# A change to a kernel

A Trainium2 kernel in Tile. Each change is traced through the code before it is run; then its result is given, and at the end why.

## The inputs

From the reference program:

~~~python
D_MODEL = 2048
BATCH = 1
SEQ = 256
DEPTH = 2
HEAD_DIM = 128
GRID_W = 64
NA_HEADS = 8
NA_WIDTH = NA_HEADS * HEAD_DIM
NA_WIN_R = 8
NA_WIN_C = 16
WA_HEADS = 8
WA_KV_HEADS = 2
WA_WIDTH = WA_HEADS * HEAD_DIM
WA_KV_WIDTH = WA_KV_HEADS * HEAD_DIM
WA_WINDOW = 128
WA_BLOCK = 128
MIX_WIDTH = NA_WIDTH + WA_WIDTH
PROJ_SPLITS = (NA_WIDTH, NA_WIDTH, NA_WIDTH, WA_WIDTH, WA_KV_WIDTH, WA_KV_WIDTH)
PROJ_WIDTH = sum(PROJ_SPLITS)
D_FF = 5632
CONV_W = 3
ROPE_THETA = 10000.0
EPS = 1e-6
NEG = -1e30
kernel_name = "hybrid_na_swa_convffn_encoder"
_drawn_inputs = setup_inputs
def setup_inputs(seed: int = 0) -> dict:
    key = jax.random.key(seed)
    ks = jax.random.split(key, 20)
    f32 = jnp.float32
    nrm = lambda k, shp, sc: jax.random.normal(k, shp, f32) * sc
    centre = jnp.zeros((CONV_W, 1), f32).at[CONV_W // 2].set(1.0)
    return {
        "x": nrm(ks[0], (BATCH, SEQ, D_MODEL), 1.0),
        "positions": jnp.arange(SEQ, dtype=jnp.int32),
        "ln1_g": 1.0 + nrm(ks[1], (DEPTH, D_MODEL), 0.02),
        "w_in": nrm(ks[2], (DEPTH, D_MODEL, PROJ_WIDTH), D_MODEL ** -0.5),
        "qn_a": 1.0 + nrm(ks[3], (DEPTH, HEAD_DIM), 0.02),
        "kn_a": 1.0 + nrm(ks[4], (DEPTH, HEAD_DIM), 0.02),
        "rpb": nrm(ks[5], (DEPTH, NA_HEADS, 2 * NA_WIN_R - 1, 2 * NA_WIN_C - 1), 0.1),
        "qn_b": 1.0 + nrm(ks[6], (DEPTH, HEAD_DIM), 0.02),
        "kn_b": 1.0 + nrm(ks[7], (DEPTH, HEAD_DIM), 0.02),
        "sink": nrm(ks[8], (DEPTH, WA_HEADS), 0.5),
        "on_a": 1.0 + nrm(ks[9], (DEPTH, NA_WIDTH), 0.02),
        "on_b": 1.0 + nrm(ks[10], (DEPTH, WA_WIDTH), 0.02),
        "w_out": nrm(ks[11], (DEPTH, MIX_WIDTH, D_MODEL), 0.5 * MIX_WIDTH ** -0.5),
        "ln2_g": 1.0 + nrm(ks[12], (DEPTH, D_MODEL), 0.02),
        "w_up": nrm(ks[13], (DEPTH, D_MODEL, 2 * D_FF), D_MODEL ** -0.5),
        "conv_w": centre[None] + nrm(ks[14], (DEPTH, CONV_W, 2 * D_FF), 0.3),
        "conv_b": nrm(ks[15], (DEPTH, 2 * D_FF), 0.01),
        "w_down": nrm(ks[16], (DEPTH, D_FF, D_MODEL), 0.5 * D_FF ** -0.5),
    }
def setup_inputs(seed=0):
    import zlib
    import numpy as np
    out = dict(_drawn_inputs(seed))
    spreads = {}
    factors = {'ln1_g': 2.709,
     'qn_a': 8.0,
     'kn_a': 8.0,
     'qn_b': 7.474,
     'kn_b': 7.626,
     'sink': 8.0,
     'on_a': 5.636,
     'on_b': 5.418,
     'ln2_g': 4.459,
     'conv_b': 8.0}
    for name, (base, spread) in spreads.items():
        noise = np.random.default_rng([zlib.crc32(name.encode()), seed]).standard_normal(out[name].shape)
        drawn = base * np.exp(spread * noise) if base else spread * noise
        out[name] = __import__('jax').numpy.asarray(drawn.astype(out[name].dtype))
    for name, factor in factors.items():
        out[name] = (out[name] * factor).astype(out[name].dtype)
    return out
~~~

## The kernel

This version passes the check below.

~~~python
import math
from contextlib import ExitStack
import numpy as np
import concourse.bass as bass
import concourse.tile as tile
from concourse import mybir
from concourse._compat import with_exitstack
from concourse.masks import make_identity
F32 = mybir.dt.float32
F32R = mybir.dt.float32r
I32 = mybir.dt.int32
AF = mybir.ActivationFunctionType
ALU = mybir.AluOpType
AX = mybir.AxisListType
P = 128
L = 2
T = 256
TT = T // P
D = 2048
KD = D // P
HD = 128
NH = 8
GRID_W = 64
WIN_R = 8
WIN_C = 16
WINDOW = 128
FF = 5632
NF = FF // P
FG = 4
PART = 8
CHUNKS = (8, 8, 8, 8, 8, 4)
MIDS = 17
NB = 4
EPS = 1e-6
NEG = -1e30
JOBS = ("va0", "kvb", "qb0", "qb1", "ka0", "qa0", "qa1", "ka1", "va1")
NJ = len(JOBS)
KW = T // 2 + WIN_C // 2 * (T // GRID_W)
SCALE = 1.0 / math.sqrt(HD)
LOAD_AHEAD = 3
SPLIT_AHEAD = 4
AHEAD_PRIO = 40
SHIFT = 56
UP_AT = 56
WARM = 14
@with_exitstack
def encoder_kernel(
    ctx: ExitStack,
    tc: tile.TileContext,
    a: dict,
    out: bass.AP,
):
    nc = tc.nc
    const = ctx.enter_context(tc.tile_pool(name="const", bufs=1))
    wp = ctx.enter_context(tc.tile_pool(name="wp", bufs=2))
    act = ctx.enter_context(tc.tile_pool(name="act", bufs=1))
    work = ctx.enter_context(tc.tile_pool(name="work", bufs=2))
    psum = ctx.enter_context(tc.tile_pool(name="psum", bufs=4, space=bass.MemoryType.PSUM))
    def load_const(name, shape, src, dt=F32):
        t = const.tile(shape, dt, name=name)
        nc.sync.dma_start(out=t, in_=src)
        return t
    x = const.tile([P, TT, D], F32, name="x")
    const.tile([P, SHIFT], F32, name="shift")
    head = const.tile([P, 2 * L * KD + 2 * T], F32, name="head")
    ln_g = head[:, 0:2 * L * KD].rearrange("p (w l k) -> p w l k", w=2, l=L)
    ident = const.tile([P, P], F32, name="ident")
    make_identity(nc, ident)
    ones = const.tile([P, P], F32, name="ones")
    nc.vector.memset(ones, 1.0)
    halfpi = const.tile([P, 1], F32, name="halfpi")
    nc.vector.memset(halfpi, math.pi / 2)
    def mm(ps, lhsT, rhs, start, stop):
        nc.tensor.matmul(ps, lhsT, rhs, start=start, stop=stop, skip_group_check=True)
    def rsqrt(ps, inv_n, dst, tag):
        n = list(dst.shape)
        v = work.tile(n, F32, name="v_" + tag, bufs=1)
        nc.vector.tensor_scalar(v, ps, inv_n, EPS, op0=ALU.mult, op1=ALU.add)
        nc.vector.tensor_scalar(dst.bitcast(I32), v.bitcast(I32), -0.5, 1597463007.0,
                                op0=ALU.mult, op1=ALU.add)
        t = work.tile(n, F32, name="t_" + tag, bufs=1)
        for _ in range(3):
            nc.vector.scalar_tensor_tensor(t, dst, -0.5, dst, op0=ALU.mult, op1=ALU.mult)
            nc.vector.tensor_mul(t, t, v)
            nc.vector.scalar_tensor_tensor(dst, t, 1.5, dst, op0=ALU.add, op1=ALU.mult)
    def split(hi, lo, src, scale=None):
        if scale is None:
            high = nc.scalar.activation(hi, src, AF.Copy)
            nc.vector.tensor_sub(lo, src, hi.bitcast(F32))
        else:
            high = nc.scalar.activation(hi, src, AF.Copy, scale=scale)
            nc.vector.scalar_tensor_tensor(lo, src, scale, hi.bitcast(F32),
                                           op0=ALU.mult, op1=ALU.subtract)
        return high
    def add_square(acc, src, first):
        sq = acc if first else work.tile([P, T], F32, name="sq", bufs=2)
        nc.scalar.activation(sq, src, AF.Square)
        if not first:
            nc.gpsimd.tensor_add(acc, acc, sq)
    xs = {}
    st = {}
    def prep_x(l, which, k, src):
        xs[k] = act.tile([P, 2, T], F32R, name=f"xs{k}")
        split(xs[k][:, 0], xs[k][:, 1], src, ln_g[:, which, l, k:k + 1])
    def square_x(nb):
        if nb == 0:
            st["ss"] = act.tile([P, TT, NB], F32, name="ss_x")
        for tt in range(TT):
            sq = work.tile([P, 512], F32, name="sqx", bufs=1)
            nc.scalar.activation(sq, x[:, tt, nb * 512:(nb + 1) * 512], AF.Square,
                                 accum_out=st["ss"][:, tt, nb:nb + 1])
    def turn_x(l, which, nb):
        for k in range(4 * nb, 4 * nb + 4, 2):
            ps = psum.tile([P, 2, T], F32, name="S", bufs=2)
            for j in range(2):
                for tt in range(TT):
                    nc.tensor.transpose(ps[:, j, tt * P:(tt + 1) * P], x[:, tt, (k + j) * P:(k + j + 1) * P], ident)
            for j in range(2):
                prep_x(l, which, k + j, ps[:, j, :])
    def stat_x(which):
        v = work.tile([P, TT], F32, name="ssum", bufs=2)
        nc.vector.reduce_sum(v, st["ss"], axis=AX.X)
        st["r1"] = act.tile([P, TT], F32, name="r1")
        rsqrt(v, 1.0 / D, st["r1"], "c2")
        if which == 1:
            d = work.tile([P, 4, HD], F32, name="tq", bufs=2)
            for tt in range(TT):
                nc.vector.tensor_scalar(d[:, tt], ident, st["r1"][:, tt:tt + 1], None, op0=ALU.mult)
            ps = psum.tile([P, T], F32, name="pv", bufs=1)
            mm(ps, ones, d[:, 0:TT].rearrange("p t d -> p (t d)"), True, True)
            st["r2"] = act.tile([P, T], F32, name="acc_b")
            nc.scalar.activation(st["r2"], ps, AF.Copy)
    def stat_o(grp):
        ps = psum.tile([P, TT], F32, name="pv", bufs=1)
        for tt in range(TT):
            mm(ps[:, tt:tt + 1], acc_o[grp][:, tt * P:(tt + 1) * P], ones[:, 0:1], True, True)
        st["ro"] = act.tile([P, TT], F32, name="ro", bufs=2)
        rsqrt(ps, 1.0 / (NH * HD), st["ro"], "c2")
    rope = {}
    def rope_base():
        W = [P, TT, HD // 2]
        posf = const.tile([P, TT], F32, name="posf")
        nc.vector.tensor_copy(posf, par["pos"])
        tmp = work.tile([P, 4, HD], F32, name="tq", bufs=2)
        r, k1, k2, r1 = (tmp[:, i].rearrange("p (t d) -> p t d", t=TT) for i in range(4))
        for tt in range(TT):
            nc.vector.tensor_scalar(r[:, tt], par["inv"], posf[:, tt:tt + 1], None, op0=ALU.mult)
        pieces = []
        rest = 2 * math.pi
        from fractions import Fraction
        rest = Fraction(0x6487ED5110B4611A62633145C06E, 1 << 108)
        for _ in range(8):
            m, e = math.frexp(float(rest))
            piece = math.floor(m * 128) * 2.0 ** (e - 7)
            pieces.append(piece)
            rest -= Fraction(piece)
        i2p = 1.0 / (2 * math.pi)
        def nearest(dst, src, unit):
            magic = 1.5 * 2.0 ** 23 * unit
            nc.vector.tensor_scalar(dst, src, i2p, magic, op0=ALU.mult, op1=ALU.add)
            nc.vector.tensor_scalar(dst, dst, magic, None, op0=ALU.subtract)
        def less(dst, k, c):
            nc.vector.scalar_tensor_tensor(dst, k, -c, dst, op0=ALU.mult, op1=ALU.add)
        yield
        nearest(k1, r, 4096.0)
        nc.vector.tensor_copy(r1, r)
        for c in pieces[:5]:
            less(r1, k1, c)
        yield
        nearest(k2, r1, 1.0)
        for c in pieces:
            less(r, k1, c)
            less(r, k2, c)
            yield
        nearest(k1, r, 1.0)
        yield
        for c in pieces[:5]:
            less(r, k1, c)
        nc.vector.tensor_scalar(r, r, 3.1415925, -3.1415925, op0=ALU.min, op1=ALU.max)
        sin = const.tile(W, F32, name="sin")
        cos = const.tile(W, F32, name="cos")
        nc.scalar.activation(k2, r, AF.Abs)
        nc.scalar.activation(sin, r, AF.Sin)
        nc.scalar.activation(cos, k2, AF.Sin, scale=-1.0, bias=halfpi)
        rope["sin"], rope["cos"] = sin, cos
    def load_qk_g(l):
        par["qk_g"] = act.tile([P, 4, HD], F32, name="qk_g")
        nc.sync.dma_start(out=par["qk_g"], in_=a["qk_g"][l].partition_broadcast(P))
    def rope_tables(l):
        h = HD // 2
        for n, w, s in (("q", 2, SCALE), ("k", 3, 1.0)):
            ta = act.tile([P, TT, HD], F32, name=f"ta_{n}")
            tb = act.tile([P, TT, HD], F32, name=f"tb_{n}")
            for tt in range(TT):
                g1, g2 = par["qk_g"][:, w, 0:h], par["qk_g"][:, w, h:HD]
                for dst, tr, g, sg in ((ta[:, tt, 0:h], "cos", g1, s), (ta[:, tt, h:HD], "cos", g2, s),
                                       (tb[:, tt, 0:h], "sin", g2, -s), (tb[:, tt, h:HD], "sin", g1, s)):
                    nc.vector.scalar_tensor_tensor(dst, rope[tr][:, tt], sg, g, op0=ALU.mult, op1=ALU.mult)
            rope[n] = ta, tb
        gq = act.tile([P, HD], F32, name="gq")
        nc.vector.tensor_scalar(gq, par["qk_g"][:, 0], SCALE, None, op0=ALU.mult)
        rope["ga"] = gq, par["qk_g"][:, 1]
    qT, kT, V, acc_o = {}, {}, {}, {}
    os = {}
    def evac_v(ps, cols, key):
        v = act.tile([P, TT, len(range(*cols.indices(512)))], F32, name="v_" + key[0], bufs=1)
        for tt in range(TT):
            nc.scalar.activation(v[:, tt, :], ps[:, tt, cols], AF.Copy, scale=st["r1"][:, tt:tt + 1])
        V[key] = v
    def evac_qk(ps, nh, kind):
        n = nh * HD
        grp, isq = kind[1], kind[0] == "q"
        qn = []
        ss = work.tile([P, TT, 4], F32, name="ss", bufs=2)
        for tt in range(TT):
            q = work.tile([P, 4, HD], F32, name="qtok", bufs=3)[:, :nh, :]
            nc.scalar.activation(q, ps[:, tt, :n].rearrange("p (h d) -> p h d", h=nh), AF.Copy,
                                 scale=st["r1"][:, tt:tt + 1])
            sq = work.tile([P, 4, HD], F32, name="tq", bufs=2)[:, :nh, :]
            nc.scalar.activation(sq, q, AF.Square)
            nc.vector.reduce_sum(ss[:, tt, :nh], sq, axis=AX.X)
            qn.append(q)
        if nh < 4:
            ssv = work.tile([P, TT, nh], F32, name="ssk", bufs=1)
            nc.vector.tensor_copy(ssv, ss[:, :, :nh])
            ss = ssv
        r = work.tile([P, TT, nh], F32, name=f"r_qk{nh}", bufs=2)
        rsqrt(ss, 1.0 / HD, r, f"qk{nh}")
        for tt in range(TT):
            q = qn[tt]
            nc.vector.tensor_mul(q, q, r[:, tt, :, None].to_broadcast([P, nh, HD]))
            if grp == "a":
                g = rope["ga"][0 if isq else 1]
                nc.vector.tensor_mul(q, q, g[:, None, :].to_broadcast([P, nh, HD]))
            else:
                ta, tb = rope["q" if isq else "k"]
                h = HD // 2
                t = work.tile([P, 4, HD], F32, name="tq", bufs=2)[:, :nh, :]
                nc.vector.tensor_mul(t[:, :, 0:h], q[:, :, h:HD], tb[:, tt, None, 0:h].to_broadcast([P, nh, h]))
                nc.vector.tensor_mul(t[:, :, h:HD], q[:, :, 0:h], tb[:, tt, None, h:HD].to_broadcast([P, nh, h]))
                nc.vector.tensor_mul(q, q, ta[:, tt, None, :].to_broadcast([P, nh, HD]))
                nc.vector.tensor_add(q, q, t)
        return qn
    def transpose_qk(qn, nh, store, base, bufs, tag):
        for p in range(0, nh, 2):
            ps = psum.tile([P, 2, T], F32, name="tr", bufs=1)
            for j in range(2):
                for tt in range(TT):
                    nc.tensor.transpose(ps[:, j, tt * P:(tt + 1) * P], qn[tt][:, p + j, :], ident)
            t = act.tile([P, 2, T], F32, name=tag, bufs=bufs)
            nc.scalar.activation(t, ps, AF.Copy)
            for j in range(2):
                store[base + p + j] = t[:, j, :]
    sm = {}
    def load_bias(l, h):
        b = work.tile([P, TT, KW], F32, name="bias", bufs=2)
        nc.sync.dma_start(out=b, in_=a["bias"][l, h])
        sm["bias", h] = b
    def scores(l, grp, h):
        q = qT[grp, h]
        k = kT[grp, h if grp == "a" else h // 4]
        ps = psum.tile([P, TT, T], F32, name="S", bufs=2)
        if grp == "a":
            p = prob_a[h % len(prob_a)]
            b = sm.pop(("bias", h))
            keys = [slice(tt * (T - KW), tt * (T - KW) + KW) for tt in range(TT)]
            init = 3e38
        else:
            p = work.tile([P, TT, T], F32, name="prob", bufs=2)
            b = par["mask_b"]
            keys = [slice(0, T)] * TT
            init = par["nsink"][:, l * NH + h:l * NH + h + 1]
        n = keys[0].stop
        for tt in range(TT):
            mm(ps[:, tt, 0:n], q[:, tt * P:(tt + 1) * P], k[:, keys[tt]], True, True)
        nm = work.tile([P, TT], F32, name="nm", bufs=3)
        rs = work.tile([P, TT], F32, name="rs", bufs=3)
        for tt in range(TT):
            nc.vector.tensor_tensor_reduce(p[:, tt, keys[tt]], ps[:, tt, 0:n], b[:, tt, :], -1.0, init,
                                           ALU.add, ALU.min, nm[:, tt:tt + 1])
        for tt in range(TT):
            nc.scalar.activation(p[:, tt, keys[tt]], p[:, tt, keys[tt]], AF.Exp, scale=-1.0,
                                 bias=nm[:, tt:tt + 1], accum_out=rs[:, tt:tt + 1])
        if grp == "b":
            es = work.tile([P, TT], F32, name="es", bufs=2)
            nc.scalar.activation(es, nm, AF.Exp, bias=par["sink"][:, l * NH + h:l * NH + h + 1])
            nc.vector.tensor_add(rs, rs, es)
        nc.vector.reciprocal(rs, rs)
        for tt in range(TT):
            nc.vector.tensor_scalar(p[:, tt, keys[tt]], p[:, tt, keys[tt]], rs[:, tt:tt + 1], None, op0=ALU.mult)
        sm[grp, h] = p
    def transpose_p(grp, h):
        p = sm.pop((grp, h))
        ps = psum.tile([P, TT, T], F32, name="tr", bufs=1)
        t = work.tile([P, TT, T], F32, name="pT", bufs=4)
        if grp == "a":
            e = KW - P
            nc.tensor.transpose(ps[:, 0, 0:P], p[:, 0, 0:P], ident)
            mm(ps[:, 0, P:KW], p[:, 1, 0:P], ident[:, 0:e], True, True)
            mm(ps[:, 1, 0:e], p[:, 0, P:T], ident[:, P - e:P], True, True)
            nc.tensor.transpose(ps[:, 1, e:KW], p[:, 1, P:T], ident)
            nc.scalar.activation(t[:, :, 0:KW], ps[:, :, 0:KW], AF.Copy)
        else:
            for kt in range(TT):
                for tt in range(TT):
                    nc.tensor.transpose(ps[:, kt, tt * P:(tt + 1) * P], p[:, tt, kt * P:(kt + 1) * P], ident)
            nc.scalar.activation(t, ps, AF.Copy)
        sm["T", grp, h] = t
    def values(l, grp, h):
        t = sm.pop(("T", grp, h))
        ps = psum.tile([P, T], F32, name="pv", bufs=1)
        if grp == "a":
            v, c = V["a", h // 4], (h % 4) * HD
            mm(ps[:, 0:KW], v[:, 0, c:c + HD], t[:, 0, 0:KW], True, False)
            mm(ps[:, T - KW:T], v[:, 1, c:c + HD], t[:, 1, 0:KW], False, True)
        else:
            v, c = V["b", 0], (h // 4) * HD
            for kt in range(TT):
                mm(ps, v[:, kt, c:c + HD], t[:, kt, :], kt == 0, kt == TT - 1)
        g = 0 if grp == "a" else 1
        if h == 0:
            acc_o[grp] = act.tile([P, T], F32, name=f"acc_{grp}")
        k = g * NH + h
        os[k] = act.tile([P, 2, T], F32R, name="mid", bufs=MIDS)
        split(os[k][:, 0], os[k][:, 1], ps, par["on_g"][:, l, g, h:h + 1])
        add_square(acc_o[grp], ps, h == 0)
    quanta = []
    side = {}
    def at(q, f, *args, half=1):
        side.setdefault((q, half), []).append((f, args))
    def two(ps, w_h, w_l, mv, first, last):
        mm(ps, w_h, mv, first, False)
        mm(ps[:, 1], w_l, mv[:, 0], False, last)
    def three(ps, terms, hv, lv, first, last, apart=False):
        n = len(terms)
        order = [(x_part, w, tt) for x_part, w in ((0, hv), (1, hv), (0, lv)) for tt in range(TT)]
        if apart:
            order.sort(key=lambda o: o[2])
        for x_part, w, tt in order:
            for i, x2 in enumerate(terms):
                mm(ps[:, tt], x2[:, x_part, tt * P:(tt + 1) * P], w[:, i],
                   first and w is hv and x_part == 0 and i == 0, last and w is lv and i == n - 1)
    cur = {}
    def banks(key, first):
        if first:
            cur[key] = psum.tile([P, TT, 512], F32, name="mm", bufs=2)
        return cur[key]
    def q_win(l, j, u):
        def body(q, half, hi, lo):
            ps = banks("in", u == 0 and half == 0)
            hv, lv = (w.rearrange("p (k n) -> p k n", k=2) for w in (hi, lo))
            k = 4 * u + 2 * half
            three(ps, (xs[k], xs[k + 1]), hv, lv, k == 0, k == KD - 2)
            if half == 0:
                return
            if u == 0 and j == 0 and l > 0:
                load_qk_g(l)
            if u == 2 and j == 1:
                rope_tables(l)
            if u == 3:
                if l == 0 and j == 0:
                    at(q + 4, done_win, q, l, j, ps, half=0)
                else:
                    done_win(q, l, j, ps)
        return body
    def done_win(q, l, j, ps):
        name = JOBS[j]
        if name == "kvb":
            evac_v(ps, slice(256, 512), ("b", 0))
            qn = evac_qk(ps, 2, "kb")
            at(q + 5, transpose_qk, qn, 2, _Keyed(kT, "b"), 0, 1, "kTb")
        elif name[0] == "v":
            g = int(name[2])
            evac_v(ps, slice(0, 512), ("a", g))
        else:
            g = int(name[2])
            grp = name[1]
            qn = evac_qk(ps, 4, name[:2])
            at(q + 3, transpose_qk, qn, 4, _Keyed(qT if name[0] == "q" else kT, grp), 4 * g,
               3 if name[0] == "q" else 2, name[0] + "T")
            if name in ("qb0", "qb1", "qa0", "ka1"):
                for i in range(4):
                    h = 4 * g + i
                    s = q + 4 + i
                    if grp == "a":
                        at(s - 3, load_bias, l, h)
                    at(s, scores, l, grp, h, half=0)
                    at(s + 2, transpose_p, grp, h)
                    at(s + 4, values, l, grp, h)
    def add_x(nb, ps, r=None):
        xv = x[:, :, nb * 512:(nb + 1) * 512]
        if r is None and not isinstance(ps, _Both):
            nc.vector.tensor_add(xv, xv, ps)
        elif r is None:
            for tt in range(TT):
                nc.vector.tensor_add(xv[:, tt], xv[:, tt], ps[:, tt])
        else:
            for tt in range(TT):
                nc.vector.scalar_tensor_tensor(xv[:, tt], ps[:, tt], r[:, tt:tt + 1], xv[:, tt],
                                               op0=ALU.mult, op1=ALU.add)
    def q_wout(l, grp, nb, u):
        def body(q, half, hi, lo):
            g = 0 if grp == "a" else 1
            ps = banks("out", u == 0 and half == 0)
            hv, lv = (w.rearrange("p (k n) -> p k n", k=2) for w in (hi, lo))
            h = 4 * u + 2 * half
            three(ps, (os[g * NH + h], os[g * NH + h + 1]), hv, lv, h == 0, h == NH - 2)
            if nb == 0 and u == 0 and half == 1:
                stat_o(grp)
            if u == 1 and half == 1:
                if grp == "b":
                    add_x(nb, ps, st["ro"])
                else:
                    whole_x(q, l, 1, nb, ps, st["ro"])
        return body
    def whole_x(q, l, which, nb, ps, r=None, after=(1, 0)):
        with tc.high_priority(offset=4 * AHEAD_PRIO if nb == NB - 1 else 0):
            add_x(nb, ps, r)
        at(q + after[0], square_x, nb, half=after[1])
        at(q + after[0], turn_x, l, which, nb, half=after[1])
        if nb == NB - 1:
            at(q + 1, stat_x, which)
    gs = {}
    def q_up(l, f, u):
        def body(q, half, hi, lo):
            if u == 0 and half == 0:
                cur["up"] = psum.tile([P, 2, 2, T], F32, name="mm", bufs=2)
            ps = cur["up"]
            hv, lv = (w.rearrange("p (k j n) -> p k j n", k=4, j=2) for w in (hi, lo))
            for j in range(2):
                for kk in range(4):
                    k = 8 * u + 4 * half + kk
                    two(ps[:, j], hv[:, kk, j], lv[:, kk, j], xs[k], k == 0, k == KD - 1)
            if u == 1 and half == 1:
                with tc.high_priority(offset=4 * AHEAD_PRIO if f == NF - 1 else 0):
                    glu(l, f, ps)
        return body
    def glu(l, f, ps):
        ux = halo[f % 2]
        r = T // GRID_W
        t = work.tile([P, 2, T], F32, name="prob", bufs=2)
        nc.scalar.activation(t, ps[:, :, 0], AF.Copy)
        nc.vector.tensor_add(t, t, ps[:, :, 1])
        nc.vector.tensor_mul(ux[:, :, r:r + T], t, st["r2"][:, None, :].to_broadcast([P, 2, T]))
        nc.gpsimd.tensor_copy(ux[:, :, 1:r], ux[:, :, T:T + r - 1])
        nc.gpsimd.tensor_copy(ux[:, :, T + r:T + 2 * r - 1], ux[:, :, r + 1:2 * r])
        y = work.tile([P, 2, T], F32, name="pT", bufs=4)
        for j in range(2):
            c = j * NF + f
            w0, w1, w2, b = (par["conv"][:, l, i, c:c + 1] for i in range(4))
            nc.scalar.activation(y[:, j, :], ux[:, j, r:r + T], AF.Identity, scale=w1, bias=b)
            for w, o in ((w0, 0), (w2, 2 * r)):
                nc.vector.scalar_tensor_tensor(y[:, j, :], ux[:, j, o:o + T], w, y[:, j, :],
                                               op0=ALU.mult, op1=ALU.add)
        nc.scalar.activation(t[:, 0, :], y[:, 0, :], AF.Silu)
        m = work.tile([P, T], F32, name="bias", bufs=2)
        st["m"] = nc.vector.tensor_mul(m, t[:, 0, :], y[:, 1, :])
        gs[f] = act.tile([P, 2, T], F32R, name="mid", bufs=MIDS)
        split(gs[f][:, 0], gs[f][:, 1], m)
        ms[f] = m
        if f % 2 and f < NF // PART * PART:
            sums_mid(f // 2, ms.pop(f - 1), ms.pop(f))
    ms, ss = {}, {}
    def sums_mid(p, m1, m2):
        a, b = slice(0, P), slice(P, T)
        v = work.tile([P, 4, HD], F32, name="tq", bufs=2)
        nc.vector.tensor_add(v[:, 0], m1[:, b], m2[:, b])
        nc.vector.tensor_sub(v[:, 1], v[:, 0], m1[:, a])
        nc.vector.tensor_sub(v[:, 2], m1[:, a], m1[:, b])
        nc.vector.tensor_sub(v[:, 3], m2[:, a], v[:, 1])
        for i in range(2):
            t = act.tile([P, 2, T], F32R, name="mid", bufs=MIDS)
            split(t[:, 0], t[:, 1], v[:, 2 * i:2 * i + 2].rearrange("p j n -> p (j n)"))
            for j in range(2):
                ss[p, 2 * i + j] = t[:, :, j * P:(j + 1) * P]
    def q_seven(l, c, i):
        f = sum(CHUNKS[:c]) + 2 * i
        p = f // 2
        a, b = slice(0, P), slice(P, T)
        def body(q, part, hi, lo):
            if i == 0 and part == 0:
                t = psum.tile([P, 2, 512], F32, name="mm", bufs=2)
                ps = {1: t[:, 0], 6: t[:, 1]}
                for n, name, k in ((5, "S", 2), (7, "S", 2), (3, "tr", 1), (4, "pv", 1)):
                    ps[n] = psum.tile([P, 512], F32, name=name, bufs=k)
                cur["seven"] = ps
            ps = cur["seven"]
            hv, lv = (w.rearrange("p (k n) -> p k n", k=2) for w in (hi, lo))
            todo = (((3, ss[p, 3]), (1, gs[f][:, :, a])),
                    ((7, ss[p, 2]), (5, ss[p, 0])),
                    ((4, gs[f + 1][:, :, b]), (6, ss[p, 1])))[part]
            for j, (n, x2) in enumerate(todo):
                for x_part, w in ((0, hv), (1, hv), (0, lv)):
                    mm(ps[n], x2[:, x_part], w[:, j], i == 0 and x_part == 0 and w is hv,
                       i == PART // 2 - 1 and w is lv)
            if i == PART // 2 - 1 and part == 2:
                with tc.high_priority(offset=AHEAD_PRIO):
                    add_seven(ps)
        return body
    def add_seven(ps):
        t = work.tile([P, 512], F32, name="sqx", bufs=1)
        x11, x12 = x[:, 0, 0:512], x[:, 0, 512:1024]
        x21, x_2, x2_ = x[:, 1, 0:512], x[:, :, 512:1024], x[:, 1, 0:1024].rearrange("p (j n) -> p j n", j=2)
        both = lambda v: v[:, None, :].to_broadcast([P, 2, 512])
        nc.vector.tensor_add(x11, x11, ps[1])
        nc.scalar.activation(t, ps[1], AF.Copy)
        nc.vector.tensor_add(t, t, ps[6])
        nc.vector.tensor_add(x12, x12, t)
        nc.vector.tensor_add(x12, x12, ps[3])
        nc.vector.tensor_add(x_2, x_2, both(ps[5]))
        nc.vector.tensor_add(t, t, ps[7])
        nc.vector.tensor_add(x2_, x2_, both(t))
        nc.vector.tensor_sub(x21, x21, ps[4])
    def q_plain(l, c):
        f0 = sum(CHUNKS[:c])
        def body(q, half, hi, lo):
            if half == 0:
                cur["dn"] = psum.tile([P, TT, 512], F32, name="mm", bufs=2)
            ps = cur["dn"][:, 0]
            hv, lv = (w.rearrange("p (k n) -> p k n", k=2) for w in (hi, lo))
            for x_part, w in ((0, hv), (1, hv), (0, lv)):
                for i in range(2):
                    mm(ps, gs[f0 + 4 * half + 2 * i + 1][:, x_part, 0:P], w[:, i],
                       half == 0 and i == 0 and x_part == 0 and w is hv, half == 1 and i == 1 and w is lv)
            if half == 1:
                xv = x[:, 0, 0:512]
                nc.vector.tensor_add(xv, xv, ps)
        return body
    def q_down(l, c, nb, g):
        f0, nf = sum(CHUNKS[:c]), CHUNKS[c]
        def body(q, half, hi, lo):
            names = {2: ("tr", "pv"), 3: ("S", "S") if l == L - 1 else ()}.get(nb, ())
            if nf < PART and names:
                if half == 0:
                    cur["end", nb] = _Both(*(psum.tile([P, 512], F32, name=n, bufs=names.count(n)) for n in names))
                ps = cur["end", nb]
            else:
                ps = cur["dn"] if nf == PART else banks(("dn", nb), g == 0 and half == 0)
            hv, lv = (w.rearrange("p (k n) -> p k n", k=2) for w in (hi, lo))
            i = FG * g + 2 * half
            three(ps, (gs[f0 + i], gs[f0 + i + 1]), hv, lv, i == 0, i == nf - 2,
                  l == L - 1 and c == len(CHUNKS) - 1 and i == nf - 2)
            if g < nf // FG - 1 or half == 0:
                return
            if c < len(CHUNKS) - 1:
                add_x(nb, ps)
            elif l + 1 < L:
                whole_x(q, l + 1, 0, nb, ps, after=((2, 1), (2, 0), (1, 1), (1, 1))[nb])
            else:
                n = 2 if nb == NB - 1 else 1
                for tt in range(TT):
                    xv = x[:, tt, nb * 512:(nb + 1) * 512]
                    nc.vector.tensor_add(xv, xv, ps[:, tt])
                    for i in range(n):
                        m = slice(nb * 512 + i * 512 // n, nb * 512 + (i + 1) * 512 // n)
                        (nc.sync, nc.scalar)[i].dma_start(out=out[:, tt, m], in_=x[:, tt, m])
        return body
    ends = []
    for l in range(L):
        for j in range(NJ):
            for u in range(4):
                quanta.append((a["w_in"][l, j, u], q_win(l, j, u), ""))
        for grp in "ba":
            for nb in range(NB):
                for u in range(2):
                    quanta.append((a["w_out"][l, 0 if grp == "a" else 1, nb, u], q_wout(l, grp, nb, u), ""))
        f = 0
        for c, nf in enumerate(CHUNKS):
            end = min(sum(CHUNKS[:c + 1]) + 1, NF)
            while f < end:
                for u in range(2):
                    quanta.append((a["w_up"][l, f, u], q_up(l, f, u), "up"))
                f += 1
            down = lambda nb, g: (a["w_down"][l, sum(CHUNKS[:c]) // FG + g, nb], q_down(l, c, nb, g), "")
            if nf == PART:
                quanta.append((a["w_plain"][l, c], q_plain(l, c), ""))
                for i in range(PART // 2):
                    quanta.append((a["w_seven"][l, c, i], q_seven(l, c, i), "seven"))
                    quanta.append(down(2 + i // 2, i % 2))
            else:
                for nb in range(NB):
                    quanta.append(down(nb, 0)[:2] + ("turn" if nb == 0 else "",))
                ends.append(len(quanta) - NB - 1)
    steps = [(q, h) for q in range(len(quanta)) for h in range(3 if quanta[q][2] == "seven" else 2)]
    for s in [s for s, (q, h) in enumerate(steps) if quanta[q][2] == "turn" and h == 0]:
        steps[s:s + 6] = steps[s:s + 6:2] + steps[s + 1:s + 6:2]
    raw, hl, left, loads, highs = {}, {}, {}, {}, {}
    def load(q, parts=1):
        if q < len(quanta):
            raw[q] = wp.tile([P, 2048], F32, name="raw", bufs=3)
            left[q] = 3 if quanta[q][2] == "seven" else 2
            m = 2048 // parts
            for j in range(parts):
                loads[q] = nc.sync.dma_start(out=raw[q][:, j * m:(j + 1) * m], in_=quanta[q][0][:, j * m:(j + 1) * m])
    def split_seven(w, part, hi, lo):
        hv, lv = (t.rearrange("p (k n) -> p k n", k=2) for t in (hi, lo))
        if part == 1:
            nc.vector.tensor_sub(w[:, 1:3], w[:, 1:3], w[:, 2:4])
            nc.vector.tensor_add(w[:, 3], w[:, 3], w[:, 1])
            nc.vector.tensor_sub(w[:, 0], w[:, 3], w[:, 0])
        return split(hv, lv, (w[:, 1::2], w[:, 1:3], w[:, 0::3])[part])
    def split_w(s, parts=1):
        if s < len(steps):
            q, half = steps[s]
            kind = quanta[q][2]
            o = UP_AT if kind == "up" else 0
            hl[s] = tuple(wp.tile([P, 1024 + 64], F32R, name=t, bufs=SPLIT_AHEAD + 1)[:, o:o + 1024]
                          for t in ("whi", "wlo"))
            with tc.high_priority(offset=AHEAD_PRIO if s >= KD // 2 else 0):
                if kind == "seven":
                    highs[s] = split_seven(raw[q].rearrange("p (k n) -> p k n", k=4), half, *hl[s])
                else:
                    m = 1024 // parts
                    for j in range(parts):
                        highs[s] = split(*(t[:, j * m:(j + 1) * m] for t in hl[s]),
                                         raw[q][:, half * 1024 + j * m:half * 1024 + (j + 1) * m])
            left[q] -= 1
            if left[q] == 0:
                del raw[q]
                load(q + LOAD_AHEAD)
    xT = []
    nc.scalar.dma_start(out=head, in_=a["head"])
    for i in range(KD // 2):
        if i == 0:
            xT.append(head[:, 2 * L * KD:].rearrange("p (j t) -> p j t", j=2))
            continue
        xT.append(act.tile([P, 2, T], F32, name="mid", bufs=MIDS))
        if i < 4:
            nc.scalar.dma_start(out=xT[i], in_=a["xT"][:, 2 * i:2 * i + 2, :])
        if i == 1:
            nc.scalar.activation(const.tile([P, 1], F32, name="junk"), halfpi, AF.Copy)
    def first_x(i):
        for j in range(2):
            prep_x(0, 0, 2 * i + j, xT[i][:, j, :])
    load(0, 4)
    for i in range(4, KD // 2):
        nc.sync.dma_start(out=xT[i], in_=a["xT"][:, 2 * i:2 * i + 2, :])
        if i % 2:
            load(i // 2 - 1)
    par = {}
    def load_x(nb):
        n = slice(nb * 512, (nb + 1) * 512)
        with tc.issue_after(loads[LOAD_AHEAD + nb].ins):
            nc.sync.dma_start(out=x[:, :, n], in_=a["x"][:, :, n])
    def square_first(nb):
        with tc.issue_after(highs[2 * (LOAD_AHEAD + nb) + 1].ins):
            square_x(nb)
    def load_rest():
        with tc.issue_after(loads[LOAD_AHEAD + NB].ins):
            load_small()
    def load_small():
        par["mask_b"] = xT[0]
        nc.sync.dma_start(out=par["mask_b"], in_=a["mask_b"])
        for n, shape, src in (
                ("sink", [P, L * NH], a["sink"].partition_broadcast(P)),
                ("on_g", [P, L, 2, NH], a["on_g"]),
                ("conv", [P, L, 4, 2 * NF], a["conv"])):
            par[n] = load_const(n, shape, src)
        par["nsink"] = const.tile([P, L * NH], F32, name="nsink")
        nc.vector.tensor_scalar(par["nsink"], par["sink"], -1.0, None, op0=ALU.mult)
    prob_a = []
    halo = []
    for i in range(2):
        halo.append(const.tile([P, 2, T + 2 * T // GRID_W], F32, name=f"halo{i}"))
        nc.gpsimd.memset(halo[i], 0.0)
    for i in range(3):
        prob_a.append(const.tile([P, TT, T], F32, name=f"prob_a{i}"))
        nc.gpsimd.memset(prob_a[i], 0.0)
    ps = psum.tile([P, T], F32, name="pv", bufs=1)
    for i in range(WARM):
        mm(ps[:, 0:P], ones, ones, True, True)
    for i in range(SPLIT_AHEAD):
        first_x(i)
        split_w(i, 2 if i == 0 else 1)
    for n, shape, dt, src in (
            ("pos", [P, TT], I32, a["pos"]),
            ("inv", [P, HD // 2], F32, a["inv"].partition_broadcast(P))):
        par[n] = load_const(n, shape, src, dt)
    load_qk_g(0)
    for nb in range(NB):
        at(1 + nb, load_x, nb, half=0)
        at(3 + nb, square_first, nb, half=0)
    at(7, stat_x, 0, half=0)
    at(5, load_rest)
    turn = rope_base()
    for i in range(12):
        at(4 + i // 6, next, turn, None, half=(i // 3) % 2)
    for s, (q, half) in enumerate(steps):
        if s + SPLIT_AHEAD < KD // 2:
            first_x(s + SPLIT_AHEAD)
        if q in ends and half == 1:
            quanta[q][1](q, half, *hl.pop(s))
            with tc.issue_after(st["m"].ins):
                split_w(s + SPLIT_AHEAD)
        else:
            split_w(s + SPLIT_AHEAD)
            quanta[q][1](q, half, *hl.pop(s))
        for f, args in side.pop((q, half), []):
            f(*args)
class _Both:
    def __init__(self, *tiles):
        self.tiles = tiles
    def __getitem__(self, i):
        return self.tiles[i[1]][i[0]]
class _Keyed:
    def __init__(self, d, k):
        self.d, self.k = d, k
    def __setitem__(self, i, v):
        self.d[self.k, i] = v
def _layout(inputs):
    f = {k: np.asarray(v) for k, v in inputs.items()}
    c = np.ascontiguousarray
    o = {}
    rows = T // GRID_W
    down = np.arange(T).reshape(rows, GRID_W).T.reshape(-1)
    o["x"] = c(f["x"][0][down].reshape(TT, P, D).transpose(1, 0, 2))
    o["xT"] = c(f["x"][0][down].T.reshape(KD, P, T).transpose(1, 0, 2))
    o["pos"] = c(f["positions"][down].reshape(TT, P).T)
    d = HD
    inv = np.float32(10000.0) ** (-np.arange(0, d, 2, dtype=np.float32) / np.float32(d))
    o["inv"] = inv.astype(np.float32)
    ln_g = np.stack([f["ln1_g"], f["ln2_g"]]).reshape(2, L, KD, P).transpose(3, 0, 1, 2)
    o["head"] = c(np.concatenate([ln_g.reshape(P, -1), o["xT"][:, :2].reshape(P, -1)], 1))
    o["qk_g"] = c(np.stack([f["qn_a"], f["kn_a"], f["qn_b"], f["kn_b"]], 1))
    o["sink"] = c(f["sink"].reshape(-1))
    o["on_g"] = c(np.stack([f["on_a"], f["on_b"]], 1).reshape(L, 2, NH, P).transpose(3, 0, 1, 2))
    conv = np.concatenate([f["conv_w"], f["conv_b"][:, None]], 1)
    o["conv"] = c(conv.reshape(L, 4, 2 * NF, P).transpose(3, 0, 1, 2))
    w = f["w_in"]
    qa, ka, va, qb = (w[:, :, i * 1024:(i + 1) * 1024] for i in range(4))
    kvb = w[:, :, 4096:]
    h = slice(0, 512), slice(512, 1024)
    js = {"kvb": kvb, "qb0": qb[..., h[0]], "qb1": qb[..., h[1]], "va0": va[..., h[0]], "va1": va[..., h[1]],
          "ka0": ka[..., h[0]], "ka1": ka[..., h[1]], "qa0": qa[..., h[0]], "qa1": qa[..., h[1]]}
    wi = np.stack([js[j] for j in JOBS], 1)
    o["w_in"] = c(wi.reshape(L, NJ, 4, 4, P, 512).transpose(0, 1, 2, 4, 3, 5)).reshape(L, NJ, 4, P, 2048)
    o["w_out"] = c(f["w_out"].reshape(L, 2, 2, 4, P, NB, 512).transpose(0, 1, 5, 2, 4, 3, 6)).reshape(
        L, 2, NB, 2, P, 2048)
    o["w_up"] = c(f["w_up"].reshape(L, 2, 8, P, 2, NF, P).transpose(0, 5, 1, 3, 2, 4, 6)).reshape(
        L, NF, 2, P, 2048)
    wd = f["w_down"]
    n = NF // PART
    four = wd[:, :n * PART * P, :1024].reshape(L, n, PART // 2, 2, P, 2, 512)
    o["w_seven"] = c(np.stack([four[:, :, :, k, :, m] for k, m in ((1, 0), (1, 1), (0, 1), (0, 0))], 4)).reshape(
        L, n, PART // 2, P, 2048)
    o["w_plain"] = c(four[:, :, :, 1, :, 0].transpose(0, 1, 3, 2, 4)).reshape(L, n, P, 2048)
    o["w_down"] = c(f["w_down"].reshape(L, NF // FG, FG, P, NB, 512).transpose(0, 1, 4, 3, 2, 5)).reshape(
        L, NF // FG, NB, P, 2048)
    r, cc = np.arange(T) // GRID_W, np.arange(T) % GRID_W
    wr = min(WIN_R, rows)
    r0 = np.clip(r - wr // 2, 0, rows - wr)
    c0 = np.clip(cc - WIN_C // 2, 0, GRID_W - WIN_C)
    inside = ((cc[None] >= c0[:, None]) & (cc[None] < c0[:, None] + WIN_C)
              & (r[None] >= r0[:, None]) & (r[None] < r0[:, None] + wr))
    dr = np.clip(r[None] - r[:, None], -(WIN_R - 1), WIN_R - 1) + WIN_R - 1
    dc = np.clip(cc[None] - cc[:, None], -(WIN_C - 1), WIN_C - 1) + WIN_C - 1
    bias = np.full((L, NH, T, T), NEG, np.float32)
    bias[:, :, inside] = f["rpb"][:, :, dr[inside], dc[inside]]
    bias = bias[:, :, down][:, :, :, down]
    bias = np.stack([bias[:, :, tt * P:(tt + 1) * P, tt * (T - KW):tt * (T - KW) + KW] for tt in range(TT)], 2)
    o["bias"] = c(bias.transpose(0, 1, 3, 2, 4))
    i = np.arange(T)
    mb = np.where(np.abs(i[:, None] - i[None]) <= WINDOW, np.float32(0), np.float32(NEG))
    mb = mb[down][:, down]
    o["mask_b"] = c(mb.reshape(TT, P, T).transpose(1, 0, 2).astype(np.float32))
    return o
def kernel(**inputs):
    import concourse.bacc as _bacc
    from concourse.bass_utils import run_bass_kernel_spmd as _run
    nc = _bacc.Bacc("TRN2", target_bir_lowering=False, num_devices=1,
                     dynamic_dma_scratch_size=1024)
    arrays, args = {}, {}
    for name, arr in _layout(inputs).items():
        arrays[f"in_{name}"] = arr
        args[name] = nc.dram_tensor(f"in_{name}", arr.shape, mybir.dt.from_np(arr.dtype),
                                    kind="ExternalInput").ap()
    out = nc.dram_tensor("out_0", (P, TT, D), F32, kind="ExternalOutput").ap()
    with tile.TileContext(nc, schedule_with_timeline_sim=True) as tc:
        encoder_kernel(tc, args, out)
    r = _run(nc, [arrays], core_ids=[0])
    y = r.results[0]["out_0"].transpose(1, 0, 2).reshape(GRID_W, T // GRID_W, D)
    return np.ascontiguousarray(y.transpose(1, 0, 2).reshape(T, D))[None]
~~~

## The check

Each version is built for the chip and then run in the instruction-level simulator with its race detector on. The run must end, and the outputs must be finite and agree with the reference within bounds. A version can fail by a data race, a semaphore race, a deadlock, NaN or inf, wrong values, a read of memory that it has not written, or a refusal by the build. The simulator fills memory that was never written with NaN and refuses most reads of bytes that still belong to an earlier tile. Tile gives a tile its slot at its first write; tiles of one tag take their slots in the order in which the code first writes them, while other ready work may be reordered; a deadlock over slots is found when the kernel is built. The race detector takes semaphore waits and drains, with what follows from them, as order. Queue order serves between TensorE's matmuls and transposes, except in the row-tile case below; on another engine it does not order a compute instruction's write after an earlier compute instruction's read, whatever the distance. It also counts as data races, when nothing orders them, two engines on one PSUM bank and 32-partition quadrant, reads included; two matmuls from different row tiles of one tiling mode into one bank and quadrant; and two Pool instructions in which different Q7 cores both read or both write the same 16 partitions, the cores being counted from each operand's start partition. A wait on an engine's compute instruction covers its earlier compute instructions. Most reads of SBUF or PSUM bytes last written under another tensor's name are refused, padding included.

## Change 1, to the kernel above

~~~diff
--- before.py
+++ after.py
@@ -68,21 +68,19 @@
     make_identity(nc, ident)
     ones = const.tile([P, P], F32, name="ones")
     nc.vector.memset(ones, 1.0)
+    power = const.tile([P, TT * 4], F32, name="power")
+    nc.vector.memset(power, -0.5)
     halfpi = const.tile([P, 1], F32, name="halfpi")
     nc.vector.memset(halfpi, math.pi / 2)
     def mm(ps, lhsT, rhs, start, stop):
         nc.tensor.matmul(ps, lhsT, rhs, start=start, stop=stop, skip_group_check=True)
     def rsqrt(ps, inv_n, dst, tag):
-        n = list(dst.shape)
-        v = work.tile(n, F32, name="v_" + tag, bufs=1)
+        v = work.tile(list(dst.shape), F32, name="v_" + tag, bufs=1)
         nc.vector.tensor_scalar(v, ps, inv_n, EPS, op0=ALU.mult, op1=ALU.add)
-        nc.vector.tensor_scalar(dst.bitcast(I32), v.bitcast(I32), -0.5, 1597463007.0,
-                                op0=ALU.mult, op1=ALU.add)
-        t = work.tile(n, F32, name="t_" + tag, bufs=1)
-        for _ in range(3):
-            nc.vector.scalar_tensor_tensor(t, dst, -0.5, dst, op0=ALU.mult, op1=ALU.mult)
-            nc.vector.tensor_mul(t, t, v)
-            nc.vector.scalar_tensor_tensor(dst, t, 1.5, dst, op0=ALU.add, op1=ALU.mult)
+        e = power[:, 0:math.prod(dst.shape[1:])]
+        if len(dst.shape) == 3:
+            e = e.rearrange("p (t h) -> p t h", t=TT)
+        nc.gpsimd.tensor_tensor(dst, v, e, op=ALU.pow)
     def split(hi, lo, src, scale=None):
         if scale is None:
             high = nc.scalar.activation(hi, src, AF.Copy)
@@ -106,8 +104,8 @@
         if nb == 0:
             st["ss"] = act.tile([P, TT, NB], F32, name="ss_x")
         for tt in range(TT):
-            sq = work.tile([P, 512], F32, name="sqx", bufs=1)
-            nc.scalar.activation(sq, x[:, tt, nb * 512:(nb + 1) * 512], AF.Square,
+            sq = work.tile([P, TT, T], F32, name="prob", bufs=2)
+            nc.scalar.activation(sq.rearrange("p t n -> p (t n)"), x[:, tt, nb * 512:(nb + 1) * 512], AF.Square,
                                  accum_out=st["ss"][:, tt, nb:nb + 1])
     def turn_x(l, which, nb):
         for k in range(4 * nb, 4 * nb + 4, 2):
@@ -203,7 +201,13 @@
     qT, kT, V, acc_o = {}, {}, {}, {}
     os = {}
     def evac_v(ps, cols, key):
-        v = act.tile([P, TT, len(range(*cols.indices(512)))], F32, name="v_" + key[0], bufs=1)
+        n = len(range(*cols.indices(512)))
+        if key[0] == "b":
+            V[key] = act.tile([P, 2, TT, n], F32R, name="v_b", bufs=1)
+            for tt in range(TT):
+                split(V[key][:, 0, tt], V[key][:, 1, tt], ps[:, tt, cols], st["r1"][:, tt:tt + 1])
+            return
+        v = act.tile([P, TT, n], F32, name="v_a", bufs=1)
         for tt in range(TT):
             nc.scalar.activation(v[:, tt, :], ps[:, tt, cols], AF.Copy, scale=st["r1"][:, tt:tt + 1])
         V[key] = v
@@ -241,21 +245,30 @@
                 nc.vector.tensor_mul(q, q, ta[:, tt, None, :].to_broadcast([P, nh, HD]))
                 nc.vector.tensor_add(q, q, t)
         return qn
-    def transpose_qk(qn, nh, store, base, bufs, tag):
+    def transpose_qk(qn, nh, store, base, bufs, tag, two_parts):
         for p in range(0, nh, 2):
             ps = psum.tile([P, 2, T], F32, name="tr", bufs=1)
             for j in range(2):
                 for tt in range(TT):
                     nc.tensor.transpose(ps[:, j, tt * P:(tt + 1) * P], qn[tt][:, p + j, :], ident)
-            t = act.tile([P, 2, T], F32, name=tag, bufs=bufs)
-            nc.scalar.activation(t, ps, AF.Copy)
-            for j in range(2):
-                store[base + p + j] = t[:, j, :]
+            if two_parts:
+                t = [act.tile([P, 2, T], F32R, name=n, bufs=k) for n, k in ((tag, bufs), ("mid", MIDS))]
+                split(*t, ps)
+                for j in range(2):
+                    store[base + p + j] = [w[:, j, :] for w in t]
+            else:
+                t = act.tile([P, 2, T], F32, name=tag, bufs=bufs)
+                nc.scalar.activation(t, ps, AF.Copy)
+                for j in range(2):
+                    store[base + p + j] = t[:, j, :]
     sm = {}
     def load_bias(l, h):
         b = work.tile([P, TT, KW], F32, name="bias", bufs=2)
         nc.sync.dma_start(out=b, in_=a["bias"][l, h])
         sm["bias", h] = b
+    def thrice(ps, w, mv, first, last):
+        for i, (p, m) in enumerate(((0, 0), (1, 0), (0, 1))):
+            mm(ps, w[p], mv[m], first and i == 0, last and i == 2)
     def scores(l, grp, h):
         q = qT[grp, h]
         k = kT[grp, h if grp == "a" else h // 4]
@@ -272,7 +285,10 @@
             init = par["nsink"][:, l * NH + h:l * NH + h + 1]
         n = keys[0].stop
         for tt in range(TT):
-            mm(ps[:, tt, 0:n], q[:, tt * P:(tt + 1) * P], k[:, keys[tt]], True, True)
+            if grp == "a":
+                mm(ps[:, tt, 0:n], q[:, tt * P:(tt + 1) * P], k[:, keys[tt]], True, True)
+            else:
+                thrice(ps[:, tt], [w[:, tt * P:(tt + 1) * P] for w in q], k, True, True)
         nm = work.tile([P, TT], F32, name="nm", bufs=3)
         rs = work.tile([P, TT], F32, name="rs", bufs=3)
         for tt in range(TT):
@@ -292,19 +308,20 @@
     def transpose_p(grp, h):
         p = sm.pop((grp, h))
         ps = psum.tile([P, TT, T], F32, name="tr", bufs=1)
-        t = work.tile([P, TT, T], F32, name="pT", bufs=4)
         if grp == "a":
+            t = work.tile([P, TT, T], F32, name="pT", bufs=4)
             e = KW - P
             nc.tensor.transpose(ps[:, 0, 0:P], p[:, 0, 0:P], ident)
-            mm(ps[:, 0, P:KW], p[:, 1, 0:P], ident[:, 0:e], True, True)
-            mm(ps[:, 1, 0:e], p[:, 0, P:T], ident[:, P - e:P], True, True)
+            nc.tensor.transpose(ps[:, 0, P:KW], p[0:e, 1, 0:P], ident[0:e, 0:e])
+            nc.tensor.transpose(ps[:, 1, 0:e], p[P - e:P, 0, P:T], ident[P - e:P, P - e:P])
             nc.tensor.transpose(ps[:, 1, e:KW], p[:, 1, P:T], ident)
             nc.scalar.activation(t[:, :, 0:KW], ps[:, :, 0:KW], AF.Copy)
         else:
             for kt in range(TT):
                 for tt in range(TT):
                     nc.tensor.transpose(ps[:, kt, tt * P:(tt + 1) * P], p[:, tt, kt * P:(kt + 1) * P], ident)
-            nc.scalar.activation(t, ps, AF.Copy)
+            t = [work.tile([P, TT, T], F32R, name="pT", bufs=4) for _ in range(2)]
+            split(*t, ps)
         sm["T", grp, h] = t
     def values(l, grp, h):
         t = sm.pop(("T", grp, h))
@@ -316,7 +333,7 @@
         else:
             v, c = V["b", 0], (h // 4) * HD
             for kt in range(TT):
-                mm(ps, v[:, kt, c:c + HD], t[:, kt, :], kt == 0, kt == TT - 1)
+                thrice(ps, [v[:, i, kt, c:c + HD] for i in range(2)], [w[:, kt, :] for w in t], kt == 0, kt == TT - 1)
         g = 0 if grp == "a" else 1
         if h == 0:
             acc_o[grp] = act.tile([P, T], F32, name=f"acc_{grp}")
@@ -368,7 +385,7 @@
         if name == "kvb":
             evac_v(ps, slice(256, 512), ("b", 0))
             qn = evac_qk(ps, 2, "kb")
-            at(q + 5, transpose_qk, qn, 2, _Keyed(kT, "b"), 0, 1, "kTb")
+            at(q + 5, transpose_qk, qn, 2, _Keyed(kT, "b"), 0, 1, "kTb", True)
         elif name[0] == "v":
             g = int(name[2])
             evac_v(ps, slice(0, 512), ("a", g))
@@ -377,7 +394,7 @@
             grp = name[1]
             qn = evac_qk(ps, 4, name[:2])
             at(q + 3, transpose_qk, qn, 4, _Keyed(qT if name[0] == "q" else kT, grp), 4 * g,
-               3 if name[0] == "q" else 2, name[0] + "T")
+               3 if name[0] == "q" else 2, name[0] + "T", grp == "b")
             if name in ("qb0", "qb1", "qa0", "ka1"):
                 for i in range(4):
                     h = 4 * g + i
@@ -386,7 +403,7 @@
                         at(s - 3, load_bias, l, h)
                     at(s, scores, l, grp, h, half=0)
                     at(s + 2, transpose_p, grp, h)
-                    at(s + 4, values, l, grp, h)
+                    at(s + (4 if grp == "a" else 3), values, l, grp, h)
     def add_x(nb, ps, r=None):
         xv = x[:, :, nb * 512:(nb + 1) * 512]
         if r is None and not isinstance(ps, _Both):
@@ -441,7 +458,7 @@
         t = work.tile([P, 2, T], F32, name="prob", bufs=2)
         nc.scalar.activation(t, ps[:, :, 0], AF.Copy)
         nc.vector.tensor_add(t, t, ps[:, :, 1])
-        nc.vector.tensor_mul(ux[:, :, r:r + T], t, st["r2"][:, None, :].to_broadcast([P, 2, T]))
+        st["u"] = nc.vector.tensor_mul(ux[:, :, r:r + T], t, st["r2"][:, None, :].to_broadcast([P, 2, T]))
         nc.gpsimd.tensor_copy(ux[:, :, 1:r], ux[:, :, T:T + r - 1])
         nc.gpsimd.tensor_copy(ux[:, :, T + r:T + 2 * r - 1], ux[:, :, r + 1:2 * r])
         y = work.tile([P, 2, T], F32, name="pT", bufs=4)
@@ -454,7 +471,7 @@
                                                op0=ALU.mult, op1=ALU.add)
         nc.scalar.activation(t[:, 0, :], y[:, 0, :], AF.Silu)
         m = work.tile([P, T], F32, name="bias", bufs=2)
-        st["m"] = nc.vector.tensor_mul(m, t[:, 0, :], y[:, 1, :])
+        nc.vector.tensor_mul(m, t[:, 0, :], y[:, 1, :])
         gs[f] = act.tile([P, 2, T], F32R, name="mid", bufs=MIDS)
         split(gs[f][:, 0], gs[f][:, 1], m)
         ms[f] = m
@@ -498,7 +515,7 @@
                     add_seven(ps)
         return body
     def add_seven(ps):
-        t = work.tile([P, 512], F32, name="sqx", bufs=1)
+        t = work.tile([P, 4, HD], F32, name="tq", bufs=2).rearrange("p a d -> p (a d)")
         x11, x12 = x[:, 0, 0:512], x[:, 0, 512:1024]
         x21, x_2, x2_ = x[:, 1, 0:512], x[:, :, 512:1024], x[:, 1, 0:1024].rearrange("p (j n) -> p j n", j=2)
         both = lambda v: v[:, None, :].to_broadcast([P, 2, 512])
@@ -690,7 +707,7 @@
             first_x(s + SPLIT_AHEAD)
         if q in ends and half == 1:
             quanta[q][1](q, half, *hl.pop(s))
-            with tc.issue_after(st["m"].ins):
+            with tc.issue_after(st["u"].ins):
                 split_w(s + SPLIT_AHEAD)
         else:
             split_w(s + SPLIT_AHEAD)
~~~

### Trace

1. Hunks in order.
- `power` [128,8] const, memset -0.5; `rsqrt` becomes one VectorE op plus `nc.gpsimd.tensor_tensor(..., op=ALU.pow)`.
- `square_x`: scratch moves from `sqx` to tag `prob` (bufs 2).
- `evac_v`: `v_b` becomes F32R [128,2,2,256], filled by `split`.
- `transpose_qk`: group b gets a high tile (`qT`/`kTb`) and a low tile (tag `mid`).
- `thrice`, used in `scores` b, bank `S`.
- `transpose_p`: a replaces two matmuls by partial transposes into bank `tr`; b takes two F32R `pT` tiles.
- `values` b uses `thrice` into `pv`.
- `done_win`: passes `two_parts`; b `values` moves to s+3.
- `glu` and main loop: the `issue_after` anchor moves from `m` to `u`.
- `add_seven`: scratch moves to `tq`; `sqx` disappears.

2. `rsqrt`. Shapes of `dst`: [128,2] (`r1`, `ro`), [128,2,2] and [128,2,4] (`r_qk`). Widths are 2, 4, 8, all within `TT * 4` = 8, and `power` is fully written by its memset. `v` is written by VectorE from `ps` (PSUM in `stat_o`), so Pool sees only SBUF operands: `v`, `e`, `dst`. All start at partition 0, so each core keeps its own 16 partitions. `v` ≥ EPS > 0, so the power is finite. Whether Pool accepts `ALU.pow` the Trainium skill does not say. This is an open risk of refusal.

3. `prob` slots. `square_x` tiles are written once and have no reader. `square_first` runs at quanta 3–6, before the first b `scores` (qb0 is j=2, q=11, s=15). Later calls come from `whole_x`, after all attention. In the last down chunk the `glu` scratch `t` has finished its readers. The size is 2·256 = 512 floats, matching the slice. Two slots suffice.

4. `v_b`. `ps[:, tt, 256:512]` is [128,256], and each of hi and lo is [128,256]. All four slices are written before `values` reads `v[:, i, kt, c:c+128]`, with c = 0 or 128. In bounds.

5. `mid` slots (17). Layer 0 starts with 7 `xT` tiles, released by step 7. Timeline by quantum:
- 12: `kTb` lo (1 live), read until `scores` h7 at s = 15+4+3 = 22.
- 14: qb0 lo ×2 (3 live), read at 15–18.
- 18: qb1 lo ×2 and `os[8]`.
- 18–25: the b `os` tiles, 8 in all.
- From 31: a `os` tiles. All lo tiles are dead after 22.

The peak stays at 16 `os` tiles, at most 17. At layer 1 the last `gs` tiles are released by the down quanta before quantum 12. No cycle arises.

6. `pT` slots (4). b now takes two per head. `transpose_p` h runs at s+2, `values` h at s+3, both half 1. For h0: s=15, transposed at 17, consumed at 18. At (18,1) the list was appended per head in order i, so `values` h0 precedes `transpose_p` h1. For the seam: h3 has s=18, values at 21; h4 has s=19, transpose at 21, appended later. At most 4 tiles are live. The size is 2 KiB per partition as before. `prob` for b is live from s half 0 to s+2 half 1, unchanged.

7. `thrice` flags. In `scores`, `ps[:, tt]` for tt=0 runs start, none, stop, and then tt=1 starts in the same bank `S`. The second start clears bits of a finished group only. In `values`, the six matmuls form one group: start at kt=0 i=0, stop at kt=1 i=2. Both operands are F32R, moving width 256. The terms are hi·hi, lo·hi, hi·lo. Sound.

8. `transpose_p` a, values. KW = 128 + 8·4 = 160 and e = 32. The old `mm(ps[:, 0, P:KW], p[:, 1, 0:P], ident[:, 0:e])` gave `p[j, 1, key]` for j<32. The new transpose of `p[0:32, 1, 0:128]` with `ident[0:32, 0:32]` gives [128,32] with the same content. The old second matmul picked queries 96..127, and so does `p[96:128, 0, 128:256]` with `ident[96:128, 96:128]`. Columns 0:160 of both halves are written before the ScalarE copy. `prob_a` is memset, so the reads are defined. The arithmetic is preserved.

9. `transpose_p` a, row tiles. Do the two new instructions share a tiling mode and a bank?
- `ps = psum.tile([P, TT, T], F32, name="tr", bufs=1)` is 2·256·4 = 2048 bytes per partition: one bank.
- Transpose 2 contracts over partitions 0–31 and writes bytes 512–640, partitions 0–127.
- Transpose 3 contracts over partitions 96–127 and writes bytes 1024–1152, partitions 0–127.

The Trainium skill, "TensorE: Matmul & The Clock Gate", states that the tile's row position follows the operands' start partition, at 0/32/64/96, and that such K=32 matmuls run concurrently. Both instructions are 32-row by 128-column tiles, at rows 0 and 96. Position 96 is listed as legal. They are adjacent on TensorE and hit all four quadrants of one bank.

10. Does anything separate them? Their inputs `p[:, 1]` and `p[:, 0]` are finished by VectorE. A wait of transpose 3 is on VectorE, not on the completion of transpose 2. The outputs are disjoint columns of one bank, and Tile gives two TensorE instructions queue order only. No drain or semaphore is written in the code. The Trainium skill, "PSUM — Partial Sum Buffer", states that different row tiles may not use one bank at the same time, that software must synchronise them, and that the collision was measured. The check exempts exactly this case from queue order. The old matmuls used K=128 and had no row tiles. First occurrence: layer 0, qa0 is j=5, q=23, s=27, `transpose_p("a", 0)` at quantum 29. It recurs for all 16 head trips. This is an unordered pair on every schedule.

11. Remaining hunks. `st["u"]` is a VectorE instruction set in the same `glu` call, so the NoSync edge points backwards and only earlier than before. In `add_seven`, `tq` is 512 floats, written by the ScalarE copy before its reads. `sums_mid` tiles of that tag release after their `split`, so a slot frees. Space: `v_b` grows 2 KiB to 4 KiB, `sqx` frees 2 KiB, the three `t_` tags go, and `power` adds one small tile; the net is near zero. Tag `qT` now mixes F32R and F32 tiles of equal size, each fully written before use.

12. Weighing. A build refusal would come first: `pow` on Pool or the transpose at row 96. Neither is shown by the printed lines to be illegal, so it remains possible only. Steps 3–8 close on slots, flags and values. Steps 9–10 find a certain conflict: row tiles 0 and 96 writing bank `tr` back to back, with queue order alone. The forecast is a PSUM bank data race at the first group-a `transpose_p`.

Verdict before the run: it fails with a data race (chance of passing: 14 in 100).

### Result

The version failed with a data race.

~~~text
PsumBankConflict: PSUM bank conflict (core 0): PE WRITE(tr_1941) and the earlier PE WRITE(tr_1941) both use PSUM bank 5, partitions 0-31, and nothing orders them: the earlier instruction is PE instruction #906 and engine PE is only synchronized with PE instructions through #840. PSUM collision: two Tensor Engine matmuls from different row tiles (stationary operands at SBUF partitions 0 and 96, tiling mode 32x128) write the same PSUM bank quadrant (partitions 0-127 and 0-127) without ordering. The PE array runs different row tiles of one tiling mode concurrently; on trn2 this is NRT error 1004 (PSUM_COLLISION) at 4 or more fp32 columns per matmul and silently wrong sums at 1-2 columns.
Prior Instruction I-1944 :  PE Matmult wait:S[DVE_49]>=267 out=[dt.float32@tr_1941_set+128:[[512, 128], [1, 32]]] in=[dt.float32@ident_73_set:[[128, 32], [1, 32]], dt.float32@prob_a0_114_set+256:[[512, 32], [1, 128]]] start_tensor_calc=True stop_tensor_calc=True is_transpose=True tile_size=(32, 128) tile_position=(0, 0) 
Current Instruction I-1945 :  PE Matmult out=[dt.float32@tr_1941_set+256:[[512, 128], [1, 32]]] in=[dt.float32@ident_73_set+12384:[[128, 32], [1, 32]], dt.float32@prob_a0_114_set+49280:[[512, 32], [1, 128]]] start_tensor_calc=True stop_tensor_calc=True is_transpose=True tile_size=(32, 128) tile_position=(96, 0) 
~~~

## Trying a fix

Steps 9 and 10 found this: I-1944 is `ps[:, 0, P:KW]` at row 0, I-1945 is `ps[:, 1, 0:e]` at row 96, both in `tr_1941`, bank 5. One must leave tiling mode 32x128; restoring the latter's full-height selector suffices.

~~~diff
--- before.py
+++ after.py
@@ -314,5 +314,5 @@
             nc.tensor.transpose(ps[:, 0, 0:P], p[:, 0, 0:P], ident)
             nc.tensor.transpose(ps[:, 0, P:KW], p[0:e, 1, 0:P], ident[0:e, 0:e])
-            nc.tensor.transpose(ps[:, 1, 0:e], p[P - e:P, 0, P:T], ident[P - e:P, P - e:P])
+            mm(ps[:, 1, 0:e], p[:, 0, P:T], ident[:, P - e:P], True, True)
             nc.tensor.transpose(ps[:, 1, e:KW], p[:, 1, P:T], ident)
             nc.scalar.activation(t[:, :, 0:KW], ps[:, :, 0:KW], AF.Copy)
~~~

The 32x128 mode is left with row tile 0 only, in `ps[:, 0, P:KW]`, so no two row tiles of one mode meet in bank `tr`. The 128-row matmul selects the same queries 96 to 127 from written columns, and no slot changes. Left over are faults the stop hid: the accuracy of `ALU.pow` and the F32R split of group b, or a later ordering fault in layer 1. These weigh lightly. Chance of passing: 87 in 100.

The patched version passed the check.

The run confirms that with the row-96 tile gone nothing else fails the check; the patched version was not run on a chip. The patch cures the fault and gives up one part of the change, the partial transpose into `ps[:, 1, 0:e]`. "One must leave tiling mode 32x128" is too strong: a separate bank or a completed wait between the two would also serve. Restoring the full-height matmul into `ps[:, 0, P:KW]` instead would also leave only one row tile of that mode. No run tested the `pow` hunk or the group-b split alone.

## Why change 1 failed

The rule comes from the message and from the Trainium skill, "PSUM — Partial Sum Buffer": different row tiles must not use one bank at once, and software must order them. The old matmuls contracted over all 128 partitions, so no row tiles existed. A chip would be harmed: each transpose writes 32 fp32 columns, at or above the 4 at which message and skill page both give error 1004 (not run on a chip).

The trace in hindsight. Steps 9 and 10 decided it.

Step 3 is false in "Later calls come from `whole_x`, after all attention": this is correct for layer 0's attention only, since the down-chunk calls precede layer 1's attention; slots were unaffected.

Step 5's bound "at most 17" holds, but its 16 is the `os` peak in the attention phase only, and the feed-forward phase was not counted; there the first chunk holds 9 `gs` tiles and 8 from `sums_mid`, 17 in all, which still fits `MIDS`.

Step 2's doubt on `ALU.pow` is settled for the build and simulator, since the patched version keeps `pow`; step 12's on row 96 is settled for the build alone, since the failing version was built and the patched version has no such tile. The run showed no second fault.

To carry over. When a change slices a matmul's or transpose's operands to fewer than 128 partitions, work out each instruction's row tile from its start partition, and check whether two different row tiles of one tiling mode write the same PSUM bank and 32-partition quadrant with only TensorE queue order between them.
